# A change to a kernel

A Trainium2 kernel in raw Bass. Each change is traced through the code before it is run; then its result is given, and at the end why.

## The inputs

From the reference program:

~~~python
D_MODEL = 1024
BATCH = 1
SEQ = 512
DEPTH = 2
CHUNK = 64
D_FF = 2816
SSD_WIDTH = D_MODEL // 2
SSD_HEAD_DIM = 64
SSD_HEADS = SSD_WIDTH // SSD_HEAD_DIM
SSD_GROUPS = 2
SSD_STATE = 64
SSD_CONV = 4
SSD_CONV_DIM = SSD_WIDTH + 2 * SSD_GROUPS * SSD_STATE
HG_WIDTH = D_MODEL - SSD_WIDTH
HG_HEADS = 8
HG_VAL_HEAD = HG_WIDTH // HG_HEADS
HG_KEY_HEAD = 64
HG_KEY_DIM = HG_HEADS * HG_KEY_HEAD
HG_CHUNK = 16
D_MIX = SSD_WIDTH + HG_WIDTH
D_PROJ = SSD_WIDTH + SSD_CONV_DIM + SSD_HEADS + 2 * HG_KEY_DIM + 2 * HG_WIDTH
NORM_EPS = 1e-6
kernel_name = "hymba_ssd_hgrn2_macaron_trunk"
_drawn_inputs = setup_inputs
def setup_inputs(seed: int = 0) -> dict:
    key = jax.random.key(seed)
    ks = jax.random.split(key, 24)
    f32 = jnp.float32
    def nrm(k, shape, fan_in):
        return jax.random.normal(k, shape, f32) * (fan_in ** -0.5)
    def gain(k, shape):
        return 1.0 + 0.05 * jax.random.normal(k, shape, f32)
    u = jax.random.uniform(ks[11], (DEPTH, SSD_HEADS), f32)
    dt0 = jnp.exp(u * (jnp.log(0.1) - jnp.log(0.001)) + jnp.log(0.001))
    dt_bias = dt0 + jnp.log(-jnp.expm1(-dt0))
    return {
        "x": jax.random.normal(ks[0], (BATCH, SEQ, D_MODEL), f32),
        "ffn1_norm": gain(ks[1], (DEPTH, D_MODEL)),
        "ffn1_w_gate": nrm(ks[2], (DEPTH, D_MODEL, D_FF), D_MODEL),
        "ffn1_w_up": nrm(ks[3], (DEPTH, D_MODEL, D_FF), D_MODEL),
        "ffn1_w_down": nrm(ks[4], (DEPTH, D_FF, D_MODEL), D_FF),
        "mix_norm": gain(ks[5], (DEPTH, D_MODEL)),
        "w_in": nrm(ks[6], (DEPTH, D_MODEL, D_PROJ), D_MODEL),
        "ssd_conv_w": nrm(ks[7], (DEPTH, SSD_CONV, SSD_CONV_DIM), SSD_CONV),
        "ssd_conv_b": 0.02 * jax.random.normal(ks[8], (DEPTH, SSD_CONV_DIM), f32),
        "ssd_dt_bias": dt_bias,
        "ssd_a_log": jnp.log(jax.random.uniform(ks[9], (DEPTH, SSD_HEADS), f32, 1.0, 16.0)),
        "ssd_d": gain(ks[10], (DEPTH, SSD_HEADS)),
        "ssd_norm_w": gain(ks[12], (DEPTH, SSD_WIDTH)),
        "hg_lb_logits": 0.5 * jax.random.normal(ks[13], (DEPTH, HG_KEY_DIM), f32),
        "hg_norm_w": gain(ks[14], (DEPTH, HG_VAL_HEAD)),
        "w_out": nrm(ks[15], (DEPTH, D_MIX, D_MODEL), D_MIX),
        "ffn2_norm": gain(ks[16], (DEPTH, D_MODEL)),
        "ffn2_w_gate": nrm(ks[17], (DEPTH, D_MODEL, D_FF), D_MODEL),
        "ffn2_w_up": nrm(ks[18], (DEPTH, D_MODEL, D_FF), D_MODEL),
        "ffn2_w_down": nrm(ks[19], (DEPTH, D_FF, D_MODEL), D_FF),
        "final_norm": gain(ks[20], (D_MODEL,)),
    }
def setup_inputs(seed=0):
    import zlib
    import numpy as np
    out = dict(_drawn_inputs(seed))
    spreads = {}
    factors = {'ssd_conv_b': 2.851}
    for name, (base, spread) in spreads.items():
        noise = np.random.default_rng([zlib.crc32(name.encode()), seed]).standard_normal(out[name].shape)
        drawn = base * np.exp(spread * noise) if base else spread * noise
        out[name] = __import__('jax').numpy.asarray(drawn.astype(out[name].dtype))
    for name, factor in factors.items():
        out[name] = (out[name] * factor).astype(out[name].dtype)
    return out
~~~

## The kernel

This version passes the check below. Parts that the changes do not touch are left out, as marked.

~~~python
import numpy as np
import concourse.bass as bass
from concourse import mybir
from concourse.alu_op_type import AluOpType as ALU
from contextlib import ExitStack
F32 = mybir.dt.float32
F32R = mybir.dt.float32r
I32 = mybir.dt.int32
ACT = mybir.ActivationFunctionType
AX = mybir.AxisListType
P = 128
DEPTH = 2
T = 512
TC = T // P
D = 1024
KD = D // P
FF = 2816
NJ = FF // P
SSD_W = 512
GN = 128
NP = 4
# ... lines 22 to 28 left out
NS = 4
BW = KD * P
UP_BLOCKS = 2 * NJ
DN_PIECES = [(0, 8), (8, 15), (15, 22)]
DN_BLOCKS = KD * len(DN_PIECES)
PROJ = ([("f", 0), ("f", 1), ("f", 2), ("f", 3), ("q", 0)]
# ... lines 35 to 57 left out
W = FFN2 + UP_BLOCKS + DN_BLOCKS
assert W % NS == 0 and MIX0 % NS == 0 and FFN2 % NS == 0
LAST_BLOCK = {n: MIX0 + i for i, (n, _, _) in enumerate(PBLOCKS)}
VALUES0 = MIX0 + PBLOCKS.index((-1, 0, 2))
assert VALUES0 + VALUES - 1 == LAST_BLOCK[-1]
WN = 0
CW = WN + 3 * KD
CB = CW + 6 * 4
SN = CB + 6
DC = SN + NP
HN = DC + NP
DTB = HN + 1
ALOG = DTB + 1
NIN = ALOG + 1
LB = NIN
OLB = LB + NP
# ... lines 74 to 85 stand in the diff
        self.sem, self.per, self.first = sem, per, before + credit + 1
    def upto(self, l, k):
        return l * self.per + (k + self.first)
class Steps:
    def __init__(self, eng, sem):
        self.eng, self.sem, self.base, self.n = eng, sem, 0, 0
    def did(self, ins):
        ins.then_inc(self.sem, 1)
# ... lines 94 to 100 stand in the diff
            return at.enter_context(nc.sbuf_tensor(name, shape, dt))
        def ev(name, per=0, before=0, credit=0):
            return Event(ctx.enter_context(nc.semaphore(name)), per, before, credit)
        par = sb("par", [P, NCOL])
        par_all = sb("par_all", [P, DEPTH, NCOL])
# ... lines 106 to 111 stand in the diff
        rg = sb("rg", [P, TC])
        rt2 = sb("rt2", [P, 2, TC], F32R)
        rg2 = sb("rg2", [P, 2, TC], F32R)
        ntn = sb("ntn", [P, 2, TC * 8])
        headsum = sb("headsum", [P, NP * 8])
        ones = sb("ones", [P, 1])
        pick2 = sb("pick2", [40, 8], F32R)
        ROW = 4 * T
        pad = sb("pad", [P, -((nc.sbuf_base + 31) // 32 * 32) % ROW // 4])
        assert nc.sbuf_base % ROW == 0, nc.sbuf_base
        hhi = sb("hhi", [P, KD, T], F32R)
        hlo = sb("hlo", [P, KD, T], F32R)
# ... lines 124 to 126 left out
        arena = sb("arena", [P, REGION // 4])
        raw = sb("raw", [P, NS, BW])
        whi = sb("whi", [P, NS, BW], F32R)
        wlo = sb("wlo", [P, NS, BW], F32R)
        x = sb("x", [P, KD, T])
        r = sb("r", [P, T])
        acbs = sb("acbs", [40, T], F32R)
        acc = sb("acc", [P, T])
        sq = sb("sq", [P, T])
        g2 = sb("g2", [P, 2, T])
        u2 = sb("u2", [P, 2, T])
        ident = sb("ident", [P, P])
        identr = sb("identr", [P, P], F32R)
        causal = sb("causal", [P, P])
        keep16 = sb("keep16", [P, T])
        def place(name, shape, kib, dt=F32, start=0):
            assert start + kib * 1024 + 4 * int(np.prod(shape[1:])) <= REGION, name
            return nc.alloc_sbuf_tensor_at(name, shape, dt, offset=base + start + int(kib * 1024))
# ... lines 145 to 150 stand in the diff
        cbm = place("cbm", [P, 2, TC, P], 12)
        acb = place("acb", [8, T], 16)
        dts = place("dts", [P, 2, TC, 8], 18)
        wend = place("wend", [P, TC, 8], 18.5)
        xr = place("xr", [P, T + 3], 19)
        th = place("th", [P, 2, T], 23.25)
        def put(name, shape, kib, dt=F32):
            return place(name, shape, kib, dt, S0)
# ... lines 159 to 161 left out
        e1 = [put(f"e1_{i}", [P, T], kib) for i, kib in enumerate((12, 50))]
        e2 = [put(f"e2_{i}", [P, T], kib) for i, kib in enumerate((14, 52))]
        e4 = [put(f"e4_{i}", [P, T], kib) for i, kib in enumerate((16, 54))]
        kdt = put("kdt", [P, TC, P], 20)
        w1 = [put(f"w1_{i}", [P, T], kib) for i, kib in enumerate((18, 56))]
        w2 = [place("w2_0", [P, T], 21.25), put("w2_1", [P, T], 58)]
# ... lines 168 to 170 left out
        e3 = [put(f"e3_{i}", [P, T], kib) for i, kib in enumerate((42, 60))]
# ... lines 172 to 195 left out
        olo = [put(f"olo{p}", [P, T], kib, F32R) for p, kib in enumerate((40, 2, 60, 58))]
        eh = u2
        ps = ctx.enter_context(nc.psum_tensor("ps", [P, 8, T], F32))
        def bank(i):
            return ps[:, i, :]
# ... lines 201 to 221 stand in the diff
        x_sum = ev("x_sum", 3 * KD, KD)
        norm_sum = ev("norm_sum", 3)
        norm_rms = ev("norm_rms", 3)
        norm_spread = ev("norm_spread", 3)
        g_out = ev("g_out", 2 * NJ, credit=2)
        u_out = ev("u_out", 2 * NJ, credit=2)
        silu_g = ev("silu_g", 2 * NJ)
        hid = ev("hid", 2 * NJ)
        hid_high = ev("hid_high", 2 * NJ)
        hid_low = ev("hid_low", 2 * NJ)
        dve_step = ctx.enter_context(nc.semaphore("dve_step"))
        proj_out = ev("proj_out", NPROJ, credit=3)
        tanh = ev("tanh", len(TANHS))
        tanh_used = ev("tanh_used", len(TANHS), credit=2)
# ... lines 236 to 299 left out
        ssd_low = ev("ssd_low", NP)
        out_turned = ev("out_turned")
        out_act = ev("out_act")
        out_dve = ev("out_dve")
# ... lines 304 to 317 stand in the diff
                    sp.dma_start(dst, src).then_inc(full[q].sem, 16)
                def ffn(wb, up, dn, i0):
                    with sp.Fori(0, UP_BLOCKS // NS - i0) as i:
                        for q in range(NS):
                            load(wb + NS * i0 + NS * i + q, q, raw[:, q, :], up[l, NS * i + q])
                    for m in range(KD):
                        for s, (j0, j1) in enumerate(DN_PIECES):
                            w = wb + UP_BLOCKS + 3 * m + s
                            load(w, w % NS, raw[:, w % NS, 0:(j1 - j0) * P], dn[l, m, :, j0 * P:j1 * P])
                ffn(0, up1, dn1, 1)
                for i, (n, k0, k1) in enumerate(PBLOCKS):
                    w = MIX0 + i
                    if n == AT["dt", 0]:
                        load(w, w % NS, raw[:, w % NS, :].rearrange("p (k m) -> p k m", k=KD)[:, :, 0:8],
                             dtw[l])
                    elif n < 0:
                        load(w, w % NS, raw[:, w % NS, :], mix[l, mix_row(n, k0)])
                    else:
                        load(w, w % NS, raw[:, w % NS, 0:(k1 - k0) * P],
                             mix[l, mix_row(n), :, k0 * P:k1 * P])
                for m in range(KD):
                    w = OUT0 + m
                    load(w, w % NS, raw[:, w % NS, :], mix[l, MIX_ROWS + m])
# ... lines 341 to 353 stand in the diff
                ins.then_inc(consts.sem, 1)
                pool.wait_ge(consts.sem, n)
            made(pool.memset(ident[:], 0.0), 1)
            made(pool.affine_select(out=ident[:], in_=ident[:], compare_op=ALU.not_equal, fill=1.0, base=0,
# ... lines 358 to 360 left out
            made(pool.affine_select(out=causal[:], in_=causal[:], compare_op=ALU.is_ge, fill=0.0, base=0,
                                    pattern=[[1, P]], channel_multiplier=-1), 5)
            made(pool.memset(keep16[:], 1.0), 6)
            made(pool.memset(keep16[:, 0:T:CH], 0.0), 7)
# ... lines 365 to 394 stand in the diff
                    act.wait_ge(full[q].sem, 16 * ((w - q) // NS + l * (W // NS)) + 16)
                    act.wait_ge(blk.sem, blk.upto(l, w - NS))
                    act.activation(whi[:, q, :], raw[:, q, :], ACT.Copy).then_inc(high.sem, 1)
                def hi_i(wb, i, q):
                    act.wait_ge(full[q].sem, 16 * (wb // NS + 1) + 16 * i + l * (16 * W // NS))
                    act.wait_ge(blk.sem, blk.upto(l, wb + q - NS) + NS * i)
                    act.activation(whi[:, q, :], raw[:, q, :], ACT.Copy).then_inc(high.sem, 1)
                def ffn(c, wb, k0, gain0):
                    def hidden(i, first):
                        for jj in range(2):
                            k = NJ * c + jj
                            if first:
                                hi_i(wb + NS, i, 2 * jj)
                            act.wait_ge(g_out.sem, g_out.upto(l, k) + 2 * i)
                            act.activation(g2[:, jj, :], g2[:, jj, :], ACT.Silu).then_inc(silu_g.sem, 1)
                            if not first:
                                hi_i(wb + NS, i, 2 * jj)
                            act.wait_ge(hid.sem, hid.upto(l, k) + 2 * i)
                            act.activation(ahi[:, 2 * i + jj, :], u2[:, jj, :], ACT.Copy).then_inc(hid_high.sem, 1)
                            hi_i(wb + NS, i, 2 * jj + 1)
                    hidden(0, True)
                    with act.Fori(1, NJ // 2) as i:
# ... lines 417 to 423 left out
                act.wait_ge(par_set.sem, par_set.upto(l, 0))
                ffn(0, 0, 0, WN)
                def ready(e, k=0):
                    act.wait_ge(e.sem, e.upto(l, k))
# ... lines 428 to 435 left out
                def conv_start(t, n):
                    i = {"B": CONV_B, "C": CONV_C}.get(t, t)
                    ready(proj_out, n)
                    do(conv_first, conv_src(t), xr[:, 0:T], ACT.Identity,
                       scale=par[:, CW + 4 * i:CW + 4 * i + 1], bias=par[:, CB + i:CB + i + 1])
# ... lines 441 to 469 left out
                def ssd_exps(p):
# ... lines 471 to 478 left out
                    for h in range(2):
                        k = 2 * p + h
                        for c in range(TC):
                            do(seg, lm[:, h, c * P:(c + 1) * P], in_tiles(bank(4 + h))[:, c, :], ACT.Relu,
                               scale=-1.0, bias=dts[:, 1, c, k:k + 1])
# ... lines 484 to 516 left out
                for n, (kind, pr) in enumerate(PROJ):
# ... lines 518 to 567 left out
                    if n == AT["z", 0]:
                        ready(to_end)
                        do(to_end_exp, wend[:], wend[:], ACT.Exp)
                    if kind == "xs":
                        conv_start(pr, n)
                        conv_tanh(pr)
                    if kind == "z":
# ... lines 575 to 580 left out
                    if kind == "g" and pr:
# ... lines 582 to 587 left out
                ssd_hi(2)
                ssd_hi(3)
                for m in range(KD):
                    hi(OUT0 + m + NS)
# ... lines 592 to 602 stand in the diff
            did, settle = own.did, own.settle
            tt, ts, stt = dve.tensor_tensor, dve.tensor_scalar, dve.scalar_tensor_tensor
            def rsqrt(e, rms, parts, src, scale):
                n, dst = src.shape[1], rms[:]
                ms, tmp = ntn[:, 0, 0:n], ntn[:, 1, 0:n]
                did(ts(ms, src, scale, EPS, ALU.mult, ALU.add))
                settle()
                did(ts(dst.bitcast(I32), ms.bitcast(I32), -0.5, MAGIC, ALU.mult, ALU.add))
                for step in range(3):
                    settle()
                    did(stt(tmp, dst, -0.5, dst, ALU.mult, ALU.mult))
                    settle()
                    did(tt(tmp, tmp, ms, ALU.mult))
                    settle()
                    ins = stt(dst, tmp, 1.5, dst, ALU.add, ALU.mult)
# ... lines 618 to 623 left out
                settle()
                did(dve.tensor_copy(parts[:, 0, :], dst))
                settle()
                tt(parts[:, 1, :], dst, parts[:, 0, :].bitcast(F32), ALU.subtract).then_inc(e.sem, 1)
            def residual(l, k, gain, update):
# ... lines 629 to 638 stand in the diff
                else:
                    dve.wait_ge(x_sum.sem, x_sum.upto(l, k - 1))
                    tt(acc[:], acc[:], sq[:], ALU.add).then_inc(x_sum.sem, 1)
            def norm(l, ph):
                dve.wait_ge(norm_sum.sem, norm_sum.upto(l, ph))
                rsqrt(norm_rms, rt, rt2, bank(NORM)[:, 0:TC], 1.0 / D)
            def norm_copy(l, ph):
                dve.wait_ge(norm_spread.sem, norm_spread.upto(l, ph))
                did(dve.tensor_copy(r[:], bank(NORM)))
# ... lines 648 to 699 stand in the diff
                def made(e, ins):
                    ins.then_inc(e.sem, 1)
                def alone():
                    settle()
# ... lines 704 to 709 stand in the diff
                    alone()
                    with dve.Fori(0, NJ // 2) as i:
                        for jj in range(2):
                            k = NJ * c + jj
                            dve.wait_ge(blk.sem, blk.upto(l, wb + 2 * jj) + NS * i)
                            made(g_out, tt(g2[:, jj, :], bank(jj), r[:], ALU.mult))
                            dve.wait_ge(blk.sem, blk.upto(l, wb + 2 * jj + 1) + NS * i)
                            made(u_out, tt(u2[:, jj, :], bank(2 + jj), r[:], ALU.mult))
                            dve.wait_ge(u_out.sem, u_out.upto(l, k) + 2 * i)
                            dve.wait_ge(silu_g.sem, silu_g.upto(l, k) + 2 * i)
                            made(hid, tt(u2[:, jj, :], g2[:, jj, :], u2[:, jj, :], ALU.mult))
# ... lines 721 to 726 stand in the diff
                            return stt(x[:, m, :], bank(DOWN + m % 2), 0.5, x[:, m, :], ALU.mult, ALU.add)
                        residual(l, k0 + m, col(gain0 + m), down)
                ffn(0, 0, 0, WN)
                norm(l, 1)
                def evac(n):
                    kind, p = PROJ[n]
                    ready(blk, LAST_BLOCK[n])
                    src = bank(n % 3)
                    if kind == "f":
                        made(proj_out, tt(g2[:, p % 2, :], src, r[:], ALU.mult))
                    elif kind == "dt":
                        made(proj_out, tt(dtb[:], src[0:8, :], r[0:8, :], ALU.mult))
                    elif kind in ("B", "C", "xs"):
                        made(proj_out, tt(xr[:, 3:T + 3], src, r[:], ALU.mult))
                    else:
                        before = [t for t in TANHS[:TANHS.index((kind, p))] if t[0] != "cv"]
                        if before:
                            ready(tanh_used, TANHS.index(before[-1]))
                        made(proj_out, stt(g2[:, 0, :], src, 0.5, r[:], ALU.mult, ALU.mult))
                def silu(kind, half, dst, e=None):
                    i = TANHS.index(kind)
                    ready(tanh, i)
                    made(tanh_used, stt(dst, th[:, i % 2, :], 1.0, half, ALU.add, ALU.mult))
# ... lines 750 to 817 left out
                def hg_tables():
# ... lines 819 to 821 left out
                    def products(dst, decays, firsts):
                        did(dve.tensor_tensor_scan(dst, decays, firsts, 0.0, ALU.mult, ALU.add))
# ... lines 824 to 1067 left out
                ssd_norm(2)
                ssd_norm(3)
                ssd_lo(2)
                ssd_lo(3)
# ... lines 1072 to 1078 stand in the diff
            own.base, own.n = ahead + DEPTH * DVE_STEPS, 0
# ... lines 1080 to 1102 stand in the diff
                mm(dst, whi[:, q, s], mh, start=start, stop=False)
                mm(dst, whi[:, q, s], ml, start=False, stop=False)
                return mm(dst, wlo[:, q, s], mh, start=False, stop=stop)
            def norm_products(l, ph):
                pe.wait_ge(x_sum.sem, x_sum.upto(l, KD * ph - 1))
                for c in range(TC):
                    last = mm(bank(NORM)[:, c:c + 1], acc[:, c * P:(c + 1) * P], ones[:, 0:1],
                              start=True, stop=True)
                last.then_inc(norm_sum.sem, 1)
            def spread(e, dst, parts):
                for c in range(TC):
                    for part in range(2):
                        last = mm(dst[:, c * P:(c + 1) * P], parts[:, part, c:c + 1].to_broadcast([P, P]), identr[:],
                                  start=part == 0, stop=part == 1)
                last.then_inc(e.sem, 1)
            def norm_spreads(l, ph):
                pe.wait_ge(norm_rms.sem, norm_rms.upto(l, ph))
                spread(norm_spread, bank(NORM), rt2)
            def h_tile(k):
                return hhi[:, k, :], hlo[:, k, :]
            with pe.Fori(0, DEPTH) as l:
                def ready(e, k=0):
                    pe.wait_ge(e.sem, e.upto(l, k))
                def norm_steps(ph, n, k):
                    if n == 0 and k in (0, KD - 1):
                        ready(x_low, KD * ph - KD + (KD - 2 if k == 0 else KD - 1))
                    if (n, k) == (0, 5):
                        norm_products(l, ph)
                    if (n, k) == (1, 3):
                        norm_spreads(l, ph)
                def ffn(c, wb):
                    ph = 2 * c
                    def begin(i, q):
                        jj, kind = q // 2, q % 2
# ... lines 1137 to 1142 stand in the diff
                        for step in range(KD + NS - 1):
# ... lines 1144 to 1150 stand in the diff
                                    last = tile_products(q, k)
                                if k == KD - 1:
                                    last.then_inc(blk.sem, 1)
                            if step == KD - 2:
# ... lines 1155 to 1174 stand in the diff
                            for s, (j0, j1) in enumerate(DN_PIECES):
                                w = wb + UP_BLOCKS + 3 * mm4 + s
                                ready(hid_low, NJ * c + j1 - 1)
                                pe.wait_ge(split.sem, split.upto(l, w) + 12 * i)
                                for j in range(j0, j1):
                                    last = products(bank(DOWN + mm4 % 2), w % NS, j - j0,
                                                    (ahi[:, j, :], alo[:, j, :]), j == 0, j == NJ - 1)
                                last.then_inc(blk.sem, 1)
                ffn(0, 0)
                def cols_of(c):
                    return slice(c * P, (c + 1) * P)
                def values(i, w):
                    q = w % NS
                    for c in range(TC):
                        for kk in range(2):
                            k = 2 * i + kk
                            rows = slice(kk * T, kk * T + T)
                            mm(bank(4 + c), hhi[:, k, cols_of(c)], whi[:, q, rows], start=k == 0, stop=False)
                            mm(bank(4 + c), hlo[:, k, cols_of(c)], whi[:, q, rows], start=False, stop=False)
                            last = mm(bank(4 + c), hhi[:, k, cols_of(c)], wlo[:, q, rows],
                                      start=False, stop=k == KD - 1)
                    last.then_inc(blk.sem, 1)
                def dt_turn():
                    for a, src in enumerate((dtb, acb)):
# ... lines 1199 to 1427 left out
                SOON, LATE = (0, 1, 4, 5, 6), (7, 2, 3)
                def out_products(m, ks):
                    w = OUT0 + m
                    for k in ks:
                        if m == 0:
                            if k < NP:
                                ready(ssd_low, k)
                            else:
# ... lines 1436 to 1442 stand in the diff
                    ready(split, OUT0 + m)
                    if m >= 2:
                        ready(proj_out, NPROJ - 2)
                    out_products(m, SOON)
                    if m == 0:
                        group_sums(1)
                    if m == 2:
                        group_spreads(1)
                for m in range(4):
# ... lines 1452 to 1458 stand in the diff
            for i, (half, c) in enumerate(OUT_PIECES):
                if i in (0, TC):
                    pe.wait_ge(x_low.sem, x_low.upto(DEPTH, half * KD // 2 - KD // 2 - 1))
                if i == TC:
                    norm_products(DEPTH, 0)
                if OUT_BANKS[i] == NORM:
                    pe.wait_ge(norm_rms.sem, norm_rms.upto(DEPTH, 0))
                for j in range(KD // 2):
                    m = half * (KD // 2) + j
                    dst = bank(OUT_BANKS[i])[:, j * P:(j + 1) * P]
                    mm(dst, hhi[:, m, c * P:(c + 1) * P], identr[:], start=True, stop=False)
                    last = mm(dst, hlo[:, m, c * P:(c + 1) * P], identr[:], start=False, stop=True)
                last.then_inc(out_turned.sem, 1)
def kernel(**inputs):
    import concourse.bacc as bacc
    from concourse.bass_utils import run_bass_kernel_spmd
    a = {k: np.asarray(v) for k, v in inputs.items()}
    def tile_cols(v):
        return np.moveaxis(v.reshape(*v.shape[:-1], -1, P), -1, -2)
    def k_major(w, j0, n):
        w = w[:, :, j0:j0 + n]
        return w.reshape(w.shape[0], -1, P, n).transpose(0, 2, 1, 3)
# ... lines 1481 to 1483 left out
    def up(gate, up_):
        t = np.stack([col_tiles(gate), col_tiles(up_)], axis=2)
        return np.ascontiguousarray(t.reshape(DEPTH, UP_BLOCKS, P, BW))
    def rows8(v):
        out = np.zeros((DEPTH, P, 1), np.float32)
        out[:, :8, 0] = v
        return out
    following = np.concatenate([a["ffn1_norm"][1:], a["final_norm"][None]])
    cols = np.concatenate([
        tile_cols(a["mix_norm"]), tile_cols(a["ffn2_norm"]), tile_cols(following),
        a["ssd_conv_w"].reshape(DEPTH, 4, 6, P).transpose(0, 3, 2, 1).reshape(DEPTH, P, 24),
        tile_cols(a["ssd_conv_b"]), tile_cols(a["ssd_norm_w"]),
        tile_cols(np.repeat(a["ssd_d"], HALF, axis=1)),
        np.tile(a["hg_norm_w"], (1, 2))[:, :, None],
# ... lines 1498 to 1503 left out
        starts[name], at = at, at + width
    blocks = [k_major(w_in, starts[kind] + P * p, P).reshape(DEPTH, P, BW) for kind, p in PROJ if kind != "dt"]
    values = k_major(w_in, starts["i"], 4 * P)
    blocks[VALUES_AFTER + 1:VALUES_AFTER + 1] = [values[:, :, 2 * i:2 * i + 2].reshape(DEPTH, P, BW) for i in range(VALUES)]
# ... lines 1508 to 1514 stand in the diff
        "mix": np.ascontiguousarray(mix), "dtw": np.ascontiguousarray(k_major(w_in, starts["dt"], 8)),
        "up2": up(a["ffn2_w_gate"], a["ffn2_w_up"]), "dn2": np.ascontiguousarray(col_tiles(a["ffn2_w_down"])),
    }
    nc = bacc.Bacc("TRN2", target_bir_lowering=False, num_devices=1)
    aps = [nc.dram_tensor(f"in_{k}", v.shape, mybir.dt.from_np(v.dtype), kind="ExternalInput").ap()
           for k, v in arrays.items()]
    out = nc.dram_tensor("out_0", a["x"].shape, F32, kind="ExternalOutput").ap()
    trunk_kernel(nc, *aps, out)
    r = run_bass_kernel_spmd(nc, [{f"in_{k}": v for k, v in arrays.items()}], core_ids=[0])
    return r.results[0]["out_0"]
~~~

## The check

Each version is built for the chip and then run in the instruction-level simulator with its race detector on. The run must end, and the outputs must be finite and agree with the reference within bounds. A version can fail by a data race, a semaphore race, a deadlock, NaN or inf, wrong values, a read of memory that it has not written, or a refusal by the build. The simulator fills memory that was never written with NaN and refuses most reads of bytes that still belong to an earlier tile.

## Change 1, to the kernel above

~~~diff
--- before.py
+++ after.py
@@ -74,12 +74,12 @@
 NEGA = OLB + NP
 NCOL = NEGA + 1
 CONV_B, CONV_C = 4, 5
-LEADS = (0, 1, 3, 4)
+LW = BW // 2
 OUT_PIECES = [(half, c) for half in range(2) for c in range(TC)]
 OUT_BANKS = (0, 1, 2, 3, 4, 5, 7, 6)
 TANHS = ([("q", 0), ("q", 1), ("cv", "B"), ("q", 2), ("cv", "C"), ("q", 3), ("g", 0)]
          + [x for p in range(NP) for x in (("cv", p), ("z", p))] + [("g", 1), ("g", 2), ("g", 3)])
-DVE_STEPS = 152
+DVE_STEPS = 162
 CONVS = ["B", "C", 0, 1, 2, 3]
 class Event:
     def __init__(self, sem, per=0, before=0, credit=0):
@@ -94,7 +94,7 @@
         self.n += 1
     def settle(self):
         self.eng.wait_ge(self.sem, self.base + self.n)
-def trunk_kernel(nc, x_in, cols, first_norm, logits, lead, up1, dn1, mix, dtw, up2, dn2, out):
+def trunk_kernel(nc, x_cols, cols, first_norm, logits, lead, up1, dn1, mix, dtw, up2, dn2, out):
     ctx = ExitStack()
     with ctx:
         def sb(name, shape, dt=F32, at=ctx):
@@ -106,6 +106,7 @@
         first = sb("first", [P, KD])
         lg = sb("lg", [P, DEPTH, NP])
         lt = sb("lt", [P, 3, NP])
+        lp = sb("lp", [P, DEPTH, NP])
         spare = sb("spare", [1, 1])
         rt = sb("rt", [P, TC])
         rh = sb("rh", [P, TC * 8])
@@ -145,6 +146,7 @@
         ahi = place("ahi", [P, NJ, T], 0, F32R)
         alo = place("alo", [P, NJ, T], 44, F32R)
         stage = place("stage", [P, TC, D], 0)
+        sq8 = place("sq8", [P, KD, T], 72)
         b = place("b", [P, NP, T], 0)
         cf = place("cf", [P, T], 8)
         bt = place("bt", [P, TC, P], 10)
@@ -201,21 +203,24 @@
         def in_tiles(ap):
             return ap.rearrange("p (c t) -> p c t", c=TC)
         DOWN, NORM = 4, 6
-        MIXED = (4, 5, 0, 2)
+        MIXED = (4, 5, 0, 2, 4, 5, 7, 6)
         GROUP0 = (TC - 1) * P
         loaded = ev("loaded")
-        x_part = [ev(f"x_part{i}") for i in range(4)]
+        gain_in = ev("gain_in")
+        x_in = [ev(f"x_in{m}") for m in range(KD)]
+        lead_in = [ev(f"lead_in{q}") for q in range(NS)]
+        lead_high = ev("lead_high")
+        lead_split = ev("lead_split")
         stored = ev("stored")
         consts = ev("consts")
         full = [ev(f"raw_full{s}") for s in range(NS)]
         high = ev("high", W)
-        split = ev("split", W)
+        split = ev("split", W, credit=1)
         blk = ev("blk", W)
         par_set = ev("par_set", 1)
         lg_max = ev("lg_max")
         lg_exp = ev("lg_exp")
-        x_turned = ev("x_turned")
-        x_tile = ev("x_tile", 3 * KD, KD, 2)
+        x_tile = ev("x_tile", 3 * KD, credit=2)
         x_high = ev("x_high", 3 * KD, KD)
         x_low = ev("x_low", 3 * KD, KD)
         x_sq = ev("x_sq", 3 * KD, KD)
@@ -304,14 +309,11 @@
         block = ctx.enter_context(nc.Block())
         @block.sync
         def _(sp):
-            sp.dma_start(par_all[:, :, 0:NIN], cols).then_inc(loaded.sem, 16)
-            sp.dma_start(first[:], first_norm).then_inc(loaded.sem, 16)
-            sp.dma_start(lg[:], logits).then_inc(loaded.sem, 16)
-            for i in range(4):
-                part = slice(i * D // 4, (i + 1) * D // 4)
-                sp.dma_start(stage[:, :, part], x_in.rearrange("b (c p) d -> p (b c) d", p=P)[:, :, part])\
-                    .then_inc(x_part[i].sem, 16)
-                sp.dma_start(raw[:, i, :], lead[0, i]).then_inc(full[i].sem, 16)
+            for m in range(KD):
+                sp.dma_start(x[:, m, :], x_cols[m]).then_inc(x_in[m].sem, 16)
+                q, part = m % NS, slice(m // NS * LW, m // NS * LW + LW)
+                sp.dma_start(raw[:, q, part], lead[0, q, :, part])\
+                    .then_inc((full if m >= NS else lead_in)[q].sem, 16)
             with sp.Fori(0, DEPTH) as l:
                 def load(w, q, dst, src):
                     sp.wait_ge(split.sem, split.upto(l, w - NS))
@@ -341,13 +343,12 @@
                 ffn(FFN2, up2, dn2, 0)
                 for q in range(NS):
                     load(W + q, q, raw[:, q, :], lead[l + 1, q])
-            for i, (half, c) in enumerate(OUT_PIECES):
-                made = out_dve if i % 2 else out_act
-                sp.wait_ge(made.sem, i // 2 + 1)
-                piece = slice(half * T, half * T + T)
-                sp.dma_start(out.rearrange("b (c p) d -> p (b c) d", p=P)[:, c, piece], stage[:, c, piece])\
+            for c in range(TC):
+                sp.wait_ge(out_act.sem, c + 1)
+                sp.wait_ge(out_dve.sem, c + 1)
+                sp.dma_start(out.rearrange("b (c p) d -> p (b c) d", p=P)[:, c, :], stage[:, c, :])\
                     .then_inc(stored.sem, 16)
-            sp.wait_ge(stored.sem, 16 * len(OUT_PIECES))
+            sp.wait_ge(stored.sem, 16 * TC)
         @block.gpsimd
         def _(pool):
             def made(ins, n):
@@ -365,30 +366,46 @@
             made(pool.memset(headsum[:], 0.0), 8)
             made(pool.memset(headsum[0:HALF, 0:31:10], 1.0), 9)
             made(pool.memset(headsum[HALF:P, 1:32:10], 1.0), 10)
-            with pool.Fori(0, DEPTH * W // NS + 1) as i:
+            pool.sem_inc(split.sem, 1)
+            for q in range(NS):
+                pool.wait_ge(lead_split.sem, NS + q + 1)
+                pool.sem_inc(split.sem, 1)
+            with pool.Fori(1, DEPTH * W // NS + 1) as i:
                 for q in range(NS):
                     pool.wait_ge(high.sem, NS * i + (q + 1))
                     pool.tensor_tensor(wlo[:, q, :], raw[:, q, :], whi[:, q, :].bitcast(F32),
                                        ALU.subtract).then_inc(split.sem, 1)
         @block.scalar
         def _(act):
-            act.wait_ge(lg_max.sem, 1)
-            act.activation(lg[:], lg[:], ACT.Exp).then_inc(lg_exp.sem, 1)
-            act.activation(par_all[:, :, NEGA:NEGA + 1], par_all[:, :, ALOG:ALOG + 1], ACT.Exp)\
-               .then_inc(lg_exp.sem, 1)
+            act.dma_start(first[:], first_norm).then_inc(gain_in.sem, 16)
+            act.dma_start(par_all[:, :, 0:NIN], cols).then_inc(loaded.sem, 16)
+            act.dma_start(lg[:], logits).then_inc(loaded.sem, 16)
+            def squares(l, k):
+                act.wait_ge(x_sum.sem, x_sum.upto(l, k - 1))
+                act.activation(sq[:], x[:, k % KD, :], ACT.Square).then_inc(x_sq.sem, 1)
             def residual(l, k, gain):
                 m = k % KD
                 act.wait_ge(x_tile.sem, x_tile.upto(l, k))
                 act.activation(hhi[:, m, :], x[:, m, :], ACT.Copy, scale=gain).then_inc(x_high.sem, 1)
-                if not (isinstance(l, int) and l == 0 and k == -KD):
-                    act.wait_ge(x_sum.sem, x_sum.upto(l, k - 1))
-                act.activation(sq[:], x[:, m, :], ACT.Square).then_inc(x_sq.sem, 1)
+                squares(l, k)
+            act.preload_act_table_set("exp_and_others")
+            act.wait_ge(gain_in.sem, 16)
             for m in range(KD):
-                residual(0, m - KD, first[:, m:m + 1])
-                if m in LEADS:
-                    q = LEADS.index(m)
+                q = m % NS
+                act.wait_ge(x_in[m].sem, 16)
+                act.activation(hhi[:, m, :], x[:, m, :], ACT.Copy, scale=first[:, m:m + 1]).then_inc(x_high.sem, 1)
+                if m < NS:
+                    act.wait_ge(lead_in[q].sem, 16)
+                    act.activation(whi[:, q, 0:LW], raw[:, q, 0:LW], ACT.Copy).then_inc(lead_high.sem, 1)
+                else:
                     act.wait_ge(full[q].sem, 16)
-                    act.activation(whi[:, q, :], raw[:, q, :], ACT.Copy).then_inc(high.sem, 1)
+                    act.activation(whi[:, q, LW:BW], raw[:, q, LW:BW], ACT.Copy).then_inc(high.sem, 1)
+                act.activation(sq8[:, m, :], x[:, m, :], ACT.Square).then_inc(x_sq.sem, 1)
+                if m == NS - 1:
+                    act.wait_ge(lg_max.sem, 1)
+                    act.activation(lg[:], lg[:], ACT.Exp).then_inc(lg_exp.sem, 1)
+                    act.activation(par_all[:, :, NEGA:NEGA + 1], par_all[:, :, ALOG:ALOG + 1], ACT.Exp)\
+                       .then_inc(lg_exp.sem, 1)
             with act.Fori(0, DEPTH) as l:
                 def hi(w, q=None):
                     q = w % NS if q is None else q
@@ -592,11 +609,10 @@
                     residual(l, KD + m, par[:, WN + KD + m:WN + KD + m + 1])
                 ffn(1, FFN2, 2 * KD, WN + 2 * KD)
             act.wait_ge(norm_rms.sem, norm_rms.upto(DEPTH, 0))
-            for i, (half, c) in enumerate(OUT_PIECES):
-                if i % 2 == 0:
-                    act.wait_ge(out_turned.sem, i + 1)
-                    act.activation(stage[:, c, half * T:half * T + T], bank(OUT_BANKS[i]), ACT.Copy,
-                                   scale=rt[:, c:c + 1]).then_inc(out_act.sem, 1)
+            for c in range(TC):
+                act.wait_ge(out_turned.sem, c + 1)
+                act.activation(stage[:, c, 0:T], bank(OUT_BANKS[c]), ACT.Copy,
+                               scale=rt[:, c:c + 1]).then_inc(out_act.sem, 1)
         @block.vector
         def _(dve):
             own = Steps(dve, dve_step)
@@ -629,10 +645,15 @@
                 update(k % KD).then_inc(x_tile.sem, 1)
                 low_and_sum(l, k, gain)
             def low_and_sum(l, k, gain):
+                low_part(l, k, gain)
+                sum_of_squares(l, k)
+            def low_part(l, k, gain):
                 m = k % KD
                 dve.wait_ge(x_high.sem, x_high.upto(l, k))
                 stt(hlo[:, m, :], x[:, m, :], gain, hhi[:, m, :].bitcast(F32), ALU.mult, ALU.subtract)\
                     .then_inc(x_low.sem, 1)
+            def sum_of_squares(l, k):
+                m = k % KD
                 dve.wait_ge(x_sq.sem, x_sq.upto(l, k))
                 if m == 0:
                     dve.tensor_copy(acc[:], sq[:]).then_inc(x_sum.sem, 1)
@@ -648,52 +669,42 @@
             for e, n in ((g_out, 2), (u_out, 2), (proj_out, 3), (x_tile, 2), (tanh_used, 2)):
                 for _ in range(n):
                     dve.sem_inc(e.sem, 1)
-            dve.wait_ge(loaded.sem, 48)
-            did(dve.tensor_copy(lt[:, 0, :], lg[:, 0, :]))
-            for d in range(1, DEPTH):
-                settle()
-                did(tt(lt[:, 0, :], lt[:, 0, :], lg[:, d, :], ALU.max))
-            settle()
-            tt(lg[:], lg[:], lt[:, 0:1, :].to_broadcast([P, DEPTH, NP]), ALU.subtract).then_inc(lg_max.sem, 1)
-            did(ts(par_all[:, :, CW:SN], par_all[:, :, CW:SN], 0.5, None, ALU.mult))
-            dve.wait_ge(lg_exp.sem, 2)
-            did(ts(par_all[:, :, NEGA:NEGA + 1], par_all[:, :, NEGA:NEGA + 1], -1.0, None, ALU.mult))
-            did(dve.tensor_copy(lt[:, 0, :], lg[:, 0, :]))
-            for d in range(1, DEPTH):
-                settle()
-                did(tt(lt[:, 0, :], lt[:, 0, :], lg[:, d, :], ALU.add))
-            settle()
-            did(dve.reciprocal(lt[:, 1, :], lt[:, 0, :]))
-            settle()
-            did(tt(lg[:], lg[:], lt[:, 1:2, :].to_broadcast([P, DEPTH, NP]), ALU.mult))
-            settle()
-            did(dve.tensor_copy(lt[:, 2, :], lg[:, 0, :]))
-            for d in range(DEPTH):
-                settle()
-                if d:
-                    did(tt(lt[:, 2, :], lt[:, 2, :], lg[:, d, :], ALU.add))
-                    settle()
-                did(tt(par_all[:, d, LB:LB + NP], lt[:, 2, :], lg[:, 0, :], ALU.subtract))
-            settle()
-            did(ts(par_all[:, :, OLB:OLB + NP], par_all[:, :, LB:LB + NP], -1.0, 1.0, ALU.mult, ALU.add))
             dve.wait_ge(consts.sem, 10)
-            def turned_in(m):
-                dve.wait_ge(x_turned.sem, m + 1)
-                dve.tensor_copy(x[:, m, :], bank(DOWN + m % 4)).then_inc(x_tile.sem, 1)
-            turned_in(0)
-            for m in range(KD):
-                if m + 1 < KD:
-                    turned_in(m + 1)
-                low_and_sum(0, m - KD, first[:, m:m + 1])
             did(dve.tensor_copy(identr[:], ident[:]))
             did(tt(pick2[:], ident[0:40, 0:8], ident[0:40, 32:40], ALU.add))
             did(ts(acbs[:], keep16[0:40, :], 0.0, None, ALU.mult))
+            def lead_low(m):
+                q, part = m % NS, slice(m // NS * LW, m // NS * LW + LW)
+                dve.wait_ge(high.sem if m >= NS else lead_high.sem, q + 1)
+                tt(wlo[:, q, part], raw[:, q, part], whi[:, q, part].bitcast(F32), ALU.subtract)\
+                    .then_inc(lead_split.sem, 1)
+            def first_sum(m):
+                dve.wait_ge(x_sq.sem, m + 1)
+                if m == 1:
+                    tt(acc[:], sq8[:, 0, :], sq8[:, 1, :], ALU.add).then_inc(x_sum.sem, 1)
+                elif m:
+                    dve.wait_ge(x_sum.sem, m)
+                    tt(acc[:], acc[:], sq8[:, m, :], ALU.add).then_inc(x_sum.sem, 1)
+            dve.sem_inc(x_sum.sem, 1)
+            for m in range(KD):
+                low_part(0, m - KD, first[:, m:m + 1])
+                lead_low(m)
+                if m == 1:
+                    dve.wait_ge(loaded.sem, 32)
+                    did(tt(lt[:, 0, :], lg[:, 0, :], lg[:, 1, :], ALU.max))
+                    settle()
+                    tt(lg[:], lg[:], lt[:, 0:1, :].to_broadcast([P, DEPTH, NP]), ALU.subtract)\
+                        .then_inc(lg_max.sem, 1)
+                if m >= NS:
+                    first_sum(2 * (m - NS))
+                    first_sum(2 * (m - NS) + 1)
             ahead = own.n
             with dve.Fori(0, DEPTH) as l:
                 own.base, own.n = l * DVE_STEPS + ahead, 0
                 dve.wait_ge(dve_step, own.base)
                 dve.wait_ge(x_low.sem, x_low.upto(l, -1))
-                dve.tensor_copy(par[:], par_all[:, l, :]).then_inc(par_set.sem, 1)
+                dve.wait_ge(lg_exp.sem, 2)
+                dve.tensor_copy(par[:, 0:NIN], par_all[:, l, 0:NIN]).then_inc(par_set.sem, 1)
                 dve.wait_ge(par_set.sem, par_set.upto(l, 0))
                 def ready(e, k=0):
                     dve.wait_ge(e.sem, e.upto(l, k))
@@ -704,6 +715,22 @@
                     did(dve.memset(spare[:], 0.0))
                 def col(c):
                     return par[:, c:c + 1]
+                def gate_bounds():
+                    did(ts(par[:, CW:SN], par[:, CW:SN], 0.5, None, ALU.mult))
+                    did(ts(par[:, NEGA:NEGA + 1], par_all[:, l, NEGA:NEGA + 1], -1.0, None, ALU.mult))
+                    did(tt(lt[:, 0, :], lg[:, 0, :], lg[:, 1, :], ALU.add))
+                    settle()
+                    did(dve.reciprocal(lt[:, 1, :], lt[:, 0, :]))
+                    settle()
+                    did(tt(lp[:], lg[:], lt[:, 1:2, :].to_broadcast([P, DEPTH, NP]), ALU.mult))
+                    settle()
+                    did(tt(lt[:, 2, :], lp[:, 0, :], lp[:, 1, :], ALU.add))
+                    did(tt(par_all[:, 0, LB:LB + NP], lp[:, 0, :], lp[:, 0, :], ALU.subtract))
+                    settle()
+                    did(tt(par_all[:, 1, LB:LB + NP], lt[:, 2, :], lp[:, 0, :], ALU.subtract))
+                    settle()
+                    did(dve.tensor_copy(par[:, LB:LB + NP], par_all[:, l, LB:LB + NP]))
+                    did(ts(par[:, OLB:OLB + NP], par_all[:, l, LB:LB + NP], -1.0, 1.0, ALU.mult, ALU.add))
                 def ffn(c, wb, k0, gain0):
                     norm(l, 2 * c)
                     norm_copy(l, 2 * c)
@@ -721,6 +748,8 @@
                             dve.wait_ge(hid_high.sem, hid_high.upto(l, k) + 2 * i)
                             made(hid_low, tt(alo[:, 2 * i + jj, :], u2[:, jj, :],
                                              ahi[:, 2 * i + jj, :].bitcast(F32), ALU.subtract))
+                    if c == 0:
+                        gate_bounds()
                     for m in range(KD):
                         def down(m):
                             ready(blk, wb + UP_BLOCKS + 3 * m + 2)
@@ -1072,7 +1101,7 @@
                 for m in range(KD):
                     def mixed(m):
                         ready(blk, OUT0 + m)
-                        return stt(x[:, m, :], bank(MIXED[m % 4]), 1.0, x[:, m, :], ALU.mult, ALU.add)
+                        return stt(x[:, m, :], bank(MIXED[m]), 1.0, x[:, m, :], ALU.mult, ALU.add)
                     residual(l, KD + m, col(WN + KD + m), mixed)
                 ffn(1, FFN2, 2 * KD, WN + 2 * KD)
                 assert own.n == DVE_STEPS, own.n
@@ -1080,23 +1109,14 @@
             dve.wait_ge(norm_sum.sem, norm_sum.upto(DEPTH, 0))
             rsqrt(norm_rms, rt, None, bank(NORM)[:, 0:TC], 1.0 / D)
             dve.wait_ge(norm_rms.sem, norm_rms.upto(DEPTH, 0))
-            for i, (half, c) in enumerate(OUT_PIECES):
-                if i % 2:
-                    dve.wait_ge(out_turned.sem, i + 1)
-                    dve.tensor_scalar(stage[:, c, half * T:half * T + T], bank(OUT_BANKS[i]), rt[:, c:c + 1], None,
-                                      ALU.mult).then_inc(out_dve.sem, 1)
+            for c in range(TC):
+                dve.wait_ge(out_turned.sem, TC + c + 1)
+                dve.tensor_scalar(stage[:, c, T:2 * T], bank(OUT_BANKS[TC + c]), rt[:, c:c + 1], None,
+                                  ALU.mult).then_inc(out_dve.sem, 1)
         @block.tensor
         def _(pe):
             mm = pe.matmul
             pe.wait_ge(consts.sem, 10)
-            for m in range(KD):
-                pe.wait_ge(x_part[m // 2].sem, 16)
-                if m >= 4:
-                    pe.wait_ge(x_tile.sem, x_tile.upto(0, m - KD - 4))
-                for c in range(TC):
-                    last = pe.transpose(bank(DOWN + m % 4)[:, c * P:(c + 1) * P], stage[:, c, m * P:(m + 1) * P],
-                                        ident[:])
-                last.then_inc(x_turned.sem, 1)
             def products(dst, q, piece, moving, start, stop):
                 s = slice(piece * P, piece * P + P)
                 mh, ml = moving
@@ -1137,6 +1157,12 @@
                         free = (g_out, u_out)[kind]
                         pe.wait_ge(free.sem, free.upto(l, NJ * c + jj - 2) + 2 * i)
                         pe.wait_ge(split.sem, split.upto(l, wb + q) + NS * i)
+                    def begin_lead(q):
+                        jj, kind = q // 2, q % 2
+                        free = (g_out, u_out)[kind]
+                        pe.wait_ge(free.sem, free.upto(l, NJ * c + jj - 2))
+                        pe.wait_ge(lead_split.sem, q + 1)
+                        pe.wait_ge(split.sem, l * (W + q + 1) + 1)
                     def tile_products(q, k):
                         return products(bank(2 * (q % 2) + q // 2), q, k, h_tile(k), k == 0, k == KD - 1)
                     def up_staggered():
@@ -1144,7 +1170,14 @@
                             for q in range(NS):
                                 k = step - q
                                 if k == 0:
-                                    begin(0, q)
+                                    if c == 0:
+                                        begin_lead(q)
+                                    else:
+                                        begin(0, q)
+                                        if q < 2:
+                                            ready(x_tile, KD + MIXED.index(2 * q))
+                                if c == 0 and k == KD // 2:
+                                    ready(split, wb + q)
                                 if q == 0 and k < KD:
                                     ready(x_low, KD * ph - KD + k)
                                 if 0 <= k < KD:
@@ -1155,20 +1188,15 @@
                                 norm_products(l, ph)
                             if step == KD:
                                 norm_spreads(l, ph)
-                    def up(i, peeled):
+                    def up(i):
                         for q in range(NS):
                             begin(i, q)
                             for k in range(KD):
-                                if peeled:
-                                    norm_steps(ph, q, k)
                                 last = tile_products(q, k)
                             last.then_inc(blk.sem, 1)
-                    if c == 0:
-                        up_staggered()
-                    else:
-                        up(0, True)
+                    up_staggered()
                     with pe.Fori(1, NJ // 2) as i:
-                        up(i, False)
+                        up(i)
                     with pe.Fori(0, 2) as i:
                         for mm4 in range(4):
                             pe.wait_ge(x_tile.sem, x_tile.upto(l, KD * ph + mm4 - 2) + 4 * i)
@@ -1436,7 +1464,7 @@
                                 ready(hg_low, k - NP)
                         moving = ((shi[:, k, :], slo[:, k, :]) if k < NP
                                   else (ohi[:, k - NP, :], olo[k - NP][:]))
-                        last = products(bank(MIXED[m % 4]), w % NS, k, moving, k == SOON[0], k == LATE[-1])
+                        last = products(bank(MIXED[m]), w % NS, k, moving, k == SOON[0], k == LATE[-1])
                     return last
                 ready(head_used, 3)
                 for m in range(4):
@@ -1452,7 +1480,8 @@
                     out_products(m, LATE).then_inc(blk.sem, 1)
                 for m in range(4, KD):
                     ready(split, OUT0 + m)
-                    ready(x_tile, KD + m - 4)
+                    if m < 6:
+                        ready(x_tile, KD + m - 4)
                     out_products(m, SOON)
                     out_products(m, LATE).then_inc(blk.sem, 1)
                 ffn(1, FFN2)
@@ -1508,7 +1537,7 @@
     up1 = up(a["ffn1_w_gate"], a["ffn1_w_up"])
     mix = np.concatenate([np.stack(blocks, axis=1), col_tiles(a["w_out"])], axis=1)
     arrays = {
-        "x": a["x"], "cols": np.ascontiguousarray(cols.transpose(1, 0, 2)),
+        "x": np.ascontiguousarray(a["x"][0].T.reshape(KD, P, T)), "cols": np.ascontiguousarray(cols.transpose(1, 0, 2)),
         "first_norm": np.ascontiguousarray(tile_cols(a["ffn1_norm"][0])),
         "logits": np.ascontiguousarray(tile_cols(a["hg_lb_logits"]).transpose(1, 0, 2)),
         "lead": np.concatenate([up1[:, :NS], up1[-1:, :NS]]), "up1": np.ascontiguousarray(up1[:, NS:]), "dn1": np.ascontiguousarray(col_tiles(a["ffn1_w_down"])),
~~~

### Trace

1. Inventory of the diff, in order.
- Constants: `LEADS` becomes `LW = 512`; `DVE_STEPS` goes from 152 to 162.
- Input `x_cols`; new SBUF `lp` (32 bytes); `sq8` in the arena at 72 KiB.
- `MIXED` grows to eight banks, adding 7 and 6.
- Events `gain_in`, `x_in`, `lead_in`, `lead_high`, `lead_split`; `split` gets credit 1; `x_tile` loses `before`; `x_turned` and `x_part` go.
- SP: eight x loads, half-block lead loads, four output stores.
- Pool: one credit increment, four relayed increments, loop from 1.
- ACT: three DMAs, a table preload, half-block `whi`, squares to `sq8`, output half 0.
- DVE: split residual helpers, lead-in loop, `gate_bounds`, output half 1.
- PE: transposes removed, `begin_lead`, staggered `up` for both FFNs, different bank waits in the output projection.
- Host: x transposed.

2. Shapes and space. `a["x"][0].T` is [1024, 512]; reshaped it is [8, 128, 512], so `x_cols[m]` matches `x[:, m, :]`. `lead[0, q, :, part]` is [128, 512], as is `raw[:, q, part]`. `sq8` spans 72 to 88 KiB, and `alo` already ends at 88 KiB, so `REGION` holds it. `lp` lies before `pad`, which is computed from `nc.sbuf_base`, so the row assert still adapts. The printed small tensors sum to under 2 KiB.

3. Does `sq8` collide with `alo` tiles 14 to 21? DVE writes those only at trips i ≥ 7, after `norm` waited for `norm_sum`. That follows PE's wait for `x_sum` = 8, the end of every `sq8` read. ACT's writes were waited for through `x_sq`. No overlap in time.

4. Lead blocks. For m=0..3 ACT waits `lead_in[q]`, writes `whi[:, q, 0:512]` and counts `lead_high` 1..4. For m=4..7 it waits `full[q]` = 16, writes the other half and counts `high` 1..4. DVE's `lead_low` waits q+1 on the matching semaphore, giving `lead_split` 1..8. `full[q]` is 16 after the lead, as the later `hi_i` formula needs: block 4 waits for 32.

5. Counts on `split`. `upto(l, w)` is now l·W+w+2. Pool adds 1 at once, then one after each `lead_split` ≥ 5, 6, 7, 8, so block q is present at q+2. SP's load of block 4 waits `split` ≥ 2, hence both halves of raw slot 0 have been read by ACT and DVE. The loop from 1 waits `high` ≥ 5 first and adds block 4 as the sixth increment, `upto(0,4)` = 6. All increments come from Pool in program order, each behind a wait. Could PE's wait of 1 be met by the wrong one? It guards nothing at l=0; `lead_split` guards the data. At l=1 it is W+q+2, exactly `upto(1, q)`.

6. PE reading halves. Pieces k=0..3 lie below column 512, covered by `lead_split` ≥ q+1. At k=4 `ready(split, wb + q)` covers the rest. `hhi` and `hlo` are covered by `ready(x_low, ...)` at q=0: `upto(0, k-8)` = k+1. The other q reach the same k in a later step.

7. `x_sum`. DVE adds 1, then m=1 makes 2 and m=2 waits `x_sum` ≥ 2; m=7 waits 7 and makes 8. `norm_products` waits `upto(0,-1)` = 8, and ACT's first loop square waits 8 as well. `acc` is first written whole at m=1. `x_tile.upto(0,0)` is now 3, two credits plus the first residual; no wait for a lead x tile remains.

8. Prologue cycle? ACT at m=3 waits `lg_max`. DVE signals it at m=1, after `x_high` 2 and `lead_high` 2, both given by ACT's m=0 and 1. `loaded` reaches 32 from ACT's two DMAs. `first` is covered by `gain_in`. ACT's Exp of `ALOG` follows DVE's wait on `loaded` through `lg_max`. PE is not needed. There is no cycle.

9. `gate_bounds`. Its `did` calls number CW, NEGA, lt0, reciprocal, lp, lt2, par_all 0, par_all 1, copy, OLB: ten, so 152+10 = 162. The Trainium skill says the DVE drain does not make a same-engine read-after-write safe. Here lt0→reciprocal, reciprocal→lp, lp→lt2, lt2→par_all 1 and par_all→copy each have a `settle()`. `lg` holds exponentials unchanged, so l=1 recomputes the same `lp`. The values are lp0−lp0 = 0 and (lp0+lp1)−lp0, as before. Halving acts on a fresh copy in `par` each layer. `par_all[..., 0:NIN]` is loaded data; `NEGA` is ACT's, behind `lg_exp` ≥ 2.

10. Who reads these `par` columns? ACT's conv reads come after its c=0 residuals, whose `x_tile` follows `gate_bounds` on DVE. Settles in the later `rsqrt` cover its `did` instructions before `proj_out`. At l=1 the overwrite follows `x_low.upto(1,-1)`, after layer 0's mixer.

11. Banks 7 and 6 for m=6 and 7 take no `x_tile` wait. Who last read them? PE has passed the m=0 LATE products, with `ready(ssd_low, 3)` and the `hg_low` waits. DVE's `ssd_lo(3)` is its last printed mixer work before the residuals, and follows `ssd_norm(3)`. ACT's `ssd_hi(3)` is likewise last before the `hi` loop. The wait inside `ssd_lo` and the bank uses in the mixer are left out. m=4 and 5 reuse banks 4 and 5 behind `x_tile` 8 and 9, the right residuals.

12. Staggered `up` for c=1. Banks are 0, 2, 1, 3 for q=0..3. Bank 0 was `MIXED` index 2 and bank 2 index 3; `ready(x_tile, KD + MIXED.index(2 * q))` waits 10 and 11. Bank 1 held the last projection, whose DVE read precedes residual 8, and `ready(x_low, 8)` covers it. That `x_low` also includes `x_high`, hence ACT's earlier reads. `norm_products` rewrites bank 6 only after `x_sum.upto(l, 15)`, which follows DVE's read of mixed tile 7.

13. Could this staggering hang? q=3 needs block FFN2+3, which ACT splits at m=7 after `blk` of OUT0+7, already issued. Residuals 8..15 need only OUT blocks. `norm_spreads` at step 8 waits for DVE's rsqrt, which needs only the sums from step 6. It advances.

14. Output. ACT takes pieces 0..3 at `out_turned` 1..4, DVE pieces 4..7 at 5..8. SP waits both counts c+1 and stores row group c; the total 64 matches. Bank 6 is piece 7, behind `norm_rms`. Down banks 4 and 5 are behind `x_low.upto(DEPTH,-1)`.

15. Legality. Pool operands are SBUF, ACT and SP issue their DMAs from permitted queues, and no Pool access touches PSUM. `preload_act_table_set` names a set that the Trainium skill's ScalarE activation page lists; the builder call itself is not shown.

16. Weighing. No fault was found. The riskiest new access is PE's write of banks 7 and 6 in the mixer output, closed by `ready(ssd_low, k)` for k=3 in LATE. The remaining risk is in left-out mixer lines and the preload call. The forecast is a pass.

Verdict before the run: it passes the check (chance of passing: 84 in 100).

### Result

The version passed the check. It also gave the right result on a Trainium2 chip.

## Why change 1 passed

A near version read memory that it had not written, or went out of bounds:

~~~text
RuntimeError: Attempt to read data for sbuf tensor par_all (id: 7) accessed memory that's partially uninitialized
~~~

From that version to this one:

~~~diff
--- before.py
+++ after.py
@@ -705,5 +705,5 @@
                 dve.wait_ge(x_low.sem, x_low.upto(l, -1))
                 dve.wait_ge(lg_exp.sem, 2)
-                dve.tensor_copy(par[:], par_all[:, l, :]).then_inc(par_set.sem, 1)
+                dve.tensor_copy(par[:, 0:NIN], par_all[:, l, 0:NIN]).then_inc(par_set.sem, 1)
                 dve.wait_ge(par_set.sem, par_set.upto(l, 0))
                 def ready(e, k=0):
@@ -718,5 +718,5 @@
                 def gate_bounds():
                     did(ts(par[:, CW:SN], par[:, CW:SN], 0.5, None, ALU.mult))
-                    did(ts(par[:, NEGA:NEGA + 1], par[:, NEGA:NEGA + 1], -1.0, None, ALU.mult))
+                    did(ts(par[:, NEGA:NEGA + 1], par_all[:, l, NEGA:NEGA + 1], -1.0, None, ALU.mult))
                     did(tt(lt[:, 0, :], lg[:, 0, :], lg[:, 1, :], ALU.add))
                     settle()
~~~

The easiest place to break was the DVE copy of `par_all` at the top of each layer. The old prologue filled `LB`, `OLB` and the negated `NEGA` for both layers before that copy. The change moves this work to `gate_bounds()`, which runs after the first FFN's hidden loop. At layer 0 only columns `0:NIN` (DMA, behind `loaded`) and `NEGA` (ACT, behind `lg_exp`) exist; `LB` to `NEGA - 1`, eight columns, are unwritten.

The passing line copies only `par[:, 0:NIN]` from `par_all[:, l, 0:NIN]`. `gate_bounds()` then writes `NEGA` from `par_all[:, l, NEGA:NEGA + 1]`, copies `LB`, and computes `OLB`, before the mixer code that follows it on DVE. So every column of `par` has a writer.

The near version copied `par_all[:, l, :]` whole. Its message, a read of `par_all` that is "partially uninitialized", fits exactly: the DMA columns and `NEGA` were written, the bound columns between them were not. The deciding rule is the check's own: a DVE copy may not read SBUF memory never written. The `NEGA` line had to change with the copy, since the narrowed copy no longer brings it into `par`.

The copied gap is rewritten later by `gate_bounds()`, so on a chip the near version would likely have given right values; not run.

The trace in hindsight. The forecast was right. Step 9 decided it: it notes that `0:NIN` is loaded data, that `NEGA` is ACT's behind `lg_exp` ≥ 2, and that `LB` and `OLB` get their writes in `gate_bounds`. It never says that those columns of `par_all` are unwritten at the first copy, so the risk is closed without being named. Recounted: ten `did` calls, 152 + 10 = 162; `split.upto(0, 4)` = 6; `x_sum` ends at 8.

Step 11 rests on left-out mixer lines for banks 7 and 6, and step 12 on the partly printed `PROJ` for bank 1. Step 15 left the preload call open. The pass settles these for the checker, and the chip gave the right result.

To carry over. When the computation of derived columns moves behind a whole-row copy of their table, list the table's columns with their writers at the first copy, narrow the copy to those written, and give each dropped column its own write before its first reader.
